# A change to a kernel

A Trainium2 kernel in raw Bass. Each change is traced through the code before it is run; then its result is given, and at the end why.

## The inputs

From the reference program:

~~~python
D_MODEL = 1024
BATCH = 1
SEQ = 256
DEPTH = 2
CHUNK = 64
N_MIXERS = 2
N_CONV_LAYERS = (DEPTH + 1) // 2
N_MLA_LAYERS = DEPTH // 2
D_FF = 2816
FFN_RES_WEIGHT = 0.5
CONV_WIDTH = 31
N_HEADS = 8
QK_NOPE = 128
QK_ROPE = 64
V_HEAD = 128
Q_LORA = 512
KV_LORA = 256
ROPE_THETA = 10000.0
Q_BLOCK = 128
RMS_EPS = 1e-6
POS_OFFSET_MAX = 65536
DEPTH_2 = 1
GRID_W = 64
CTX_LEN = 256
HG_HEADS = 4
HG_DK = 128
HG_DV = 128
HG_KEY = HG_HEADS * HG_DK
HG_VAL = HG_HEADS * HG_DV
HG_CHUNK = 64
ATT_HEADS = 8
ATT_KV_HEADS = 2
ATT_HEAD_DIM = 64
ATT_GROUPS = ATT_HEADS // ATT_KV_HEADS
ATT_Q = ATT_HEADS * ATT_HEAD_DIM
ATT_KV = ATT_KV_HEADS * ATT_HEAD_DIM
ROPE_AXIS_DIM = ATT_HEAD_DIM // 2
N_EXPERTS = 16
EC_CAPACITY_FACTOR = 2
EXPERT_FF = 1024
IN_SPLITS = (HG_KEY, HG_KEY, HG_KEY, HG_VAL, HG_VAL, ATT_Q, ATT_KV, ATT_KV, D_MODEL, D_MODEL)
IN_COLS = 3 * HG_KEY + 2 * HG_VAL + ATT_Q + 2 * ATT_KV + 2 * D_MODEL
N_MOD = 6
NORM_EPS = 1e-6
_drawn_inputs = setup_inputs
def setup_inputs(seed=0):
    out = dict(first_inputs(seed))
    for name, value in second_inputs(seed + 1).items():
        if name != "x":
            out[name + "_2"] = value
    return out
def setup_inputs(seed=0):
    import zlib
    import numpy as np
    out = dict(_drawn_inputs(seed))
    spreads = {}
    factors = {'ffn_norm1': 4.048,
     'mix_norm': 3.57,
     'ffn_norm2': 4.658,
     'conv_norm': 3.602,
     'mla_q_norm': 8.0,
     'mla_kv_norm': 8.0,
     'ctx_2': 4.542,
     'b_mod_2': 3.941,
     'norm2_g_2': 3.02,
     'hg_norm_g_2': 4.694,
     'q_norm_g_2': 8.0,
     'k_norm_g_2': 8.0}
    for name, (base, spread) in spreads.items():
        noise = np.random.default_rng([zlib.crc32(name.encode()), seed]).standard_normal(out[name].shape)
        drawn = base * np.exp(spread * noise) if base else spread * noise
        out[name] = __import__('jax').numpy.asarray(drawn.astype(out[name].dtype))
    for name, factor in factors.items():
        out[name] = (out[name] * factor).astype(out[name].dtype)
    return out
~~~

## The kernel

This version passes the check below. Parts that the changes do not touch are left out, as marked.

~~~python
from contextlib import ExitStack
import numpy as np
import concourse.bass as bass
from concourse import mybir
F32 = mybir.dt.float32
F32R = mybir.dt.float32r
I32 = mybir.dt.int32
U8 = mybir.dt.uint8
BF16 = mybir.dt.bfloat16
ALU = mybir.AluOpType
ACT = mybir.ActivationFunctionType
AX_X = mybir.AxisListType.X
P = 128
D = 1024
KD = D // P
T = 256
TT = T // P
# ... lines 18 to 21 left out
FF_CHUNK = 256
FF_STEPS = FF // FF_CHUNK
CONV_W = 31
# ... lines 25 to 33 left out
EXPERTS, CAP, EFF = 16, 32, 1024
LEVELS = [64, 32, 16, 8, 4, 2, 1]
ROUND_WIDE, ROUND_DIAG = len(LEVELS), len(LEVELS) + 1
ROUNDS = len(LEVELS) + 2
STREAM = [("ffn0", 33), ("pw1", 8), ("mod", 24), ("pw2", 4), ("ffn1", 33), ("ffn2", 33), ("mla_a", 4), ("uq", 4),
          ("ukv", 2), ("mla_o", 4), ("ffn3", 33), ("w_in", 21), ("branch", 4), ("w_out", 4), ("experts", 12 * EXPERTS)]
FIRST = {}
_at = 0
for _name, _n in STREAM:
    FIRST[_name] = _at
    _at += _n
SPLIT = ("ffn0", "pw1", "pw2", "ffn1", "ffn2", "ffn3")
# ... lines 46 to 49 left out
        for _s in range(_n):
            HALF[FIRST[_name] + _s] = 2 * len(HALF)
X_PIECES = {"ffn0": 4, "pw1": 2, "pw2": 2, "ffn1": 4, "ffn2": 4, "ffn3": 4}
X_BEFORE = {name: sum(list(X_PIECES.values())[:i]) for i, name in enumerate(X_PIECES)}
# ... lines 54 to 63 stand in the diff
ROWS_B = {"c_2": 0, "c_ctx_2": 8, "b_mod_2": 16, "norm1_g_2": 64, "norm2_g_2": 72, "hg_lb_logits_2": 80,
          "hg_norm_g_2": 96, "final_norm_g_2": 100}
N_ROWS_B = 108
CONST = {}
def constant_table():
    p = np.arange(P)
    parts = {
        "ident": np.eye(P),
# ... lines 72 to 74 left out
    def rotation(half):
        m = np.zeros((P, P))
        for col in range(P):
            if col % (2 * half) < half:
                m[col + half, col] = -1.0
            else:
                m[col - half, col] = 1.0
# ... lines 82 to 84 left out
    rows = np.repeat(np.arange(T // 64, dtype=np.float32), 64)
# ... lines 86 to 89 left out
    ang = np.where((d // axis_dim == 0)[:, None], rows[None, :], cols[None, :]).astype(np.float32)
# ... lines 91 to 115 left out
def build(nc, x, positions, ffn_norm1, ffn1_w1, ffn1_w3, ffn1_w2, mix_norm, ffn_norm2, ffn2_w1, ffn2_w3, ffn2_w2,
# ... lines 117 to 120 left out
    vectors_a = {"ffn_norm1": ffn_norm1, "mix_norm": mix_norm, "ffn_norm2": ffn_norm2, "conv_norm": conv_norm,
                 "mla_q_norm": mla_q_norm, "mla_kv_norm": mla_kv_norm, "final_norm": final_norm}
    vectors_b = {"c_2": c_2, "c_ctx_2": c_ctx_2, "b_mod_2": b_mod_2, "norm1_g_2": norm1_g_2, "norm2_g_2": norm2_g_2,
                 "hg_lb_logits_2": hg_lb_logits_2, "hg_norm_g_2": hg_norm_g_2, "final_norm_g_2": final_norm_g_2}
    def as_rows(a):
        names = " ".join("abc"[:len(a.shape)])
        flat = a if len(a.shape) == 1 else a.rearrange(f"{names} -> ({names})")
        return flat.rearrange("(r f) -> r f", f=P)
    with ExitStack() as ctx:
        def sb(name, shape, dt=F32):
            return ctx.enter_context(nc.sbuf_tensor(name, shape, dt))
        sems = {}
        def sem(name):
            if name not in sems:
                sems[name] = ctx.enter_context(nc.semaphore(name))
            return sems[name]
        ps = ctx.enter_context(nc.psum_tensor("banks", [P, 8, 512], F32))
        def banks(first, n):
            return ps[:, first:first + n, :].rearrange("p b c -> p (b c)")
# ... lines 140 to 144 left out
        rstd = sb("rstd", [P, 2 * T])
        consts = sb("consts", [P, CONSTANTS.shape[1]])
        mask = sb("mask", [P, len(LEVELS) + 1, P], U8)
        vec_a = sb("vec_a", [P, N_ROWS_A])
        vec_b = sb("vec_b", [P, N_ROWS_B])
        qk_gain = sb("qk_gain", [P, 2])
# ... lines 151 to 153 left out
        tok = sb("tok", [P, TT, D])
# ... lines 155 to 157 left out
        router = sb("router", [P, KD, EXPERTS])
        pos_i = sb("pos_i", [P, T], I32)
# ... lines 160 to 172 left out
        x_split = split_tensor("x_split", [P, 2, KD, T], LOW + HALF_BUFS * SLOT)
        hid_split = split_tensor("hid_split", [P, 2, 2, 2, T], LOW + HALF_BUFS * SLOT + 2 * KD * T)
        def const(name, rows=P):
            a, b = CONST[name]
            return consts[0:rows, a:b]
        ident, ones = const("ident"), const("ones")
# ... lines 179 to 192 left out
        rows_a, rows_b, rows_dw = r0.take(P, rows=N_ROWS_A), r0.take(P, rows=N_ROWS_B), r0.take(D, rows=CONV_W)
        mask_in = r0.take(len(LEVELS) + 1, P).bitcast(I32)
        r1 = Region()
        PAD = CONV_W - 1
        conv_in, conv_acc, glu_sig = r1.take(KD, PAD + T), r1.take(KD, T), r1.take(2, 2 * T)
# ... lines 198 to 255 left out
        def wait_free(sp, n, more=0):
            if n >= SLOTS:
                sp.wait_ge(slot_free, n - SLOTS + 1 + more)
        def wait_full(pe, n, more=0):
            pe.wait_ge(slot_full[n % SLOTS], 16 * (n // SLOTS + 1) + more)
        def wait_done(eng, n, more=0):
            if n in HALF:
                eng.wait_ge(half_done, HALF[n] + 2 + more)
            else:
                eng.wait_ge(slot_free, n + 1 + more)
# ... lines 266 to 286 left out
        def _(sp):
            def load(n, src, view, more=0):
                wait_free(sp, n, more)
                sp.dma_start(view, src).then_inc(slot_full[n % SLOTS], 16)
            def cols(n, w, first, width, k_tiles):
                load(n, w.rearrange("(k p) c -> p k c", p=P)[:, :, first:first + width],
# ... lines 293 to 298 stand in the diff
                def up(n, w, c, more):
                    wait_free(sp, n, more)
                    src = w.rearrange("(k p) (s c) -> s p k c", p=P, c=FF_CHUNK)[bass.ds(c, 1)]
                    sp.dma_start(slot(n).rearrange("p (k c) -> p k c", k=KD),
                                 src.rearrange("o p k c -> p (o k) c")).then_inc(slot_full[n % SLOTS], 16)
                def down(n, c, more):
                    wait_free(sp, n, more)
                    src = w2.rearrange("(s k p) c -> s p k c", p=P, k=2)[bass.ds(c, 1)]
                    sp.dma_start(slot(n).rearrange("p (k c) -> p k c", k=2),
# ... lines 308 to 313 stand in the diff
                    up(n, w1, c + 1, 0)
                    up(n + 1, w3, c + 1, 0)
                    down(n + 2, c, 0)
                with sp.Fori(0, (FF_STEPS - 1 - first) // 2) as i:
                    for j in range(first, first + 2):
# ... lines 319 to 324 left out
            for j in range(KD):
                cols(FIRST["pw1"] + j, conv_w_pw1[0], D * (j % 2) + 256 * (j // 2), 256, KD)
            for c in range(12):
                for half in range(2):
                    n = FIRST["mod"] + 2 * c + half
                    load(n, w_mod_2[0].rearrange("(k p) c -> p k c", p=P)[:, 4 * half:4 * half + 4, 512 * c:512 * c + 512],
                         slot(n).rearrange("p (k c) -> p k c", k=4))
            for j in range(4):
                cols(FIRST["pw2"] + j, conv_w_pw2[0], 256 * j, 256, KD)
# ... lines 334 to 354 left out
            def expert_slot(s, e, more=None):
                n = FIRST["experts"] + 12 * e + s
                view = slot(n).rearrange("p (k c) -> p k c", k=2)
                src = exp_tiles[s][e] if more is None else exp_tiles[s][e:][bass.ds(more, 1)].rearrange("o p k c -> p (o k) c")
                sp.dma_start(view, src).then_inc(slot_full[n % SLOTS], 16)
            for s in range(SLOTS):
                wait_free(sp, FIRST["experts"] + s)
                expert_slot(s, 0)
            sp.wait_ge(sem("merged_ready"), 1)
# ... lines 364 to 366 left out
            for s in range(SLOTS):
                sp.wait_ge(slot_free, FIRST["experts"] + s + 1)
                expert_slot(s, 1)
            with sp.Fori(0, EXPERTS - 2) as i:
                for s in range(12):
                    e, s = (1, s + 6) if s < 6 else (2, s - 6)
                    wait_free(sp, FIRST["experts"] + 12 * e + s, 12 * i)
                    expert_slot(s, e, i)
            for s in range(SLOTS, 12):
                wait_free(sp, FIRST["experts"] + 12 * (EXPERTS - 1) + s)
                expert_slot(s, EXPERTS - 1)
            for t in range(TT):
                sp.wait_ge(sem("rows_out"), 2 * t + 2)
                sp.dma_start(out[0].rearrange("(t p) d -> t p d", p=P)[t], tok[:, t, :]).then_inc(sem("stored"), 16)
            sp.wait_ge(sem("stored"), 16 * TT)
        @block.tensor
        def _(pe):
            mm = pe.matmul
            def done(ins):
                ins.then_inc(slot_free, 1)
# ... lines 387 to 398 left out
            pe.wait_ge(sem("consts_in"), 16)
            pe.wait_ge(sem("x_in"), 16)
            for k in range(KD):
# ... lines 402 to 414 stand in the diff
            x_in = xn[:, :, T:2 * T]
            def ffn(f):
                n0 = FIRST[f"ffn{f}"]
                steps = FF_STEPS * f
                def up(n, bank, more, first=False):
                    for o in range(2):
                        wait_split(n, o, more)
                        for k in range(KD):
                            if first and o == 0 and k % 2 == 0:
# ... lines 424 to 436 left out
                up(n0, 4, 0, first=True)
                sum_squares(f"ffn{f}", KD, T, 7)
                if f > 0:
                    pe.wait_ge(sem("h_updated"), 4 * UPDATES[f])
                for b in range(4):
                    mm(banks(b, 1), zero_w[:, 0:P], zero_w[:, :], start=True, stop=False, skip_group_check=True)
                up(n0 + 1, 6, 0)
                pe.wait_ge(sem("rstd_ready"), NORM[f"ffn{f}"])
# ... lines 445 to 459 left out
            def square_product(name, n_slots, src, bank0=0, k_tiles=KD, half_cols=256):
                for j in range(n_slots):
                    n = FIRST[name] + j
                    wait_full(pe, n)
                    per = half_cols // P
                    for o in range(per):
                        tile = j * per + o
                        for k in range(k_tiles):
                            last = mm(ps[:, bank0 + tile // 2, (tile % 2) * T:(tile % 2) * T + T],
                                      slot(n)[:, k * half_cols + o * P:k * half_cols + o * P + P], src[:, k, :],
                                      start=(k == 0), stop=(k == k_tiles - 1))
# ... lines 471 to 484 stand in the diff
                if j >= 4 and j % 2 == 0:
                    pe.wait_ge(sem("glu_ready"), j // 2 - 1)
                split_product(n, j % 4)
# ... lines 488 to 494 left out
            def tap(q):
# ... lines 496 to 500 left out
                mm(ps[:, 7, c:c + T], diag[:, q % DIAGS, :], conv_in[:, j, w:w + T], start=(w == 0),
                   stop=(w == CONV_W - 1)).then_inc(sem("diag_used"), 1)
            pe.wait_ge(sem("cond_ready"), 1)
            for c in range(12):
                if c >= 2:
                    pe.wait_ge(sem("mod_copied"), c - 1)
                for half in range(2):
                    n = FIRST["mod"] + 2 * c + half
                    wait_full(pe, n)
                    for j in range(4):
                        last = mm(ps[32 * j:32 * j + 32, 5 + c % 2, :], cond_pad[:, 4 * half + j, :],
                                  slot(n)[:, 512 * j:512 * j + 512], start=(half == 0), stop=(half == 1))
# ... lines 513 to 518 left out
            pe.wait_ge(sem("ctx_in"), 16)
            for k in range(KD):
                for t in range(TT):
                    last = pe.transpose(ps[:, k // 2, (k % 2) * T + t * P:(k % 2) * T + t * P + P],
                                        tok[:, t, k * P:k * P + P], ident)
            last.then_inc(sem("ctx_turned"), 1)
# ... lines 525 to 531 stand in the diff
            ffn(1)
            ffn(2)
            sum_squares("mla", KD, T, 4)
            pe.wait_ge(sem("xn_ready"), XN["mla"])
            for j in range(4):
                n = FIRST["mla_a"] + j
                wait_full(pe, n)
                for o in range(2):
                    for k in range(KD):
                        if j < 3:
                            last = mm(ps[:, j, o * T:o * T + T], slot(n)[:, k * 256 + o * P:k * 256 + o * P + P],
                                      x_in[:, k, :], start=(k == 0), stop=(k == KD - 1))
                        else:
                            last = mm(ps[64 * o:64 * o + 64, j, 0:T], slot(n)[:, k * ROPE:k * ROPE + ROPE],
                                      x_in[:, k, :], start=(k == 0), stop=(k == KD - 1))
                done(last)
            sum_squares("mla_q", 4, T, 4)
            sum_squares("mla_kv", 2, T, 7, 4)
            pe.wait_ge(sem("xn_ready"), XN["mla_kv"])
# ... lines 551 to 786 left out
            pe.wait_ge(sem("router_in"), 16)
# ... lines 788 to 822 left out
            def expert(more, e, take, first=False, final=False):
# ... lines 824 to 833 left out
                pe.wait_ge(sem("x_exp_taken"), 2 if first else 2 + KD)
# ... lines 835 to 851 left out
                for d in range(KD):
                    half = d // 4
# ... lines 854 to 857 left out
            def take_first(s):
                if s < SLOTS:
                    wait_full(pe, FIRST["experts"] + s)
                    return slot(FIRST["experts"] + s)
# ... lines 862 to 873 left out
            expert(0, 0, take_first, first=True)
            def take_later(s, more, e):
                n = FIRST["experts"] + 12 * e + s
# ... lines 877 to 881 left out
            sum_squares("final2", KD, T, 4)
            pe.wait_ge(sem("xn_ready"), XN["final2"])
            for t in range(TT):
                for k in range(KD):
                    last = pe.transpose(ps[:, 2 * t + k // 4, (k % 4) * P:(k % 4) * P + P], x_in[:, k, t * P:t * P + P], ident)
                    if k % 4 == 3:
                        last.then_inc(sem("out_turned"), 1)
# ... lines 889 to 915 stand in the diff
                act.wait_ge(sem("log_ready"), NORM[m])
                fn(rstd[:, region:region + n], std[:, region:region + n], ACT.Exp, scale=-0.5
                   ).then_inc(sem("rstd_ready"), 1)
            x_in = xn[:, :, T:2 * T]
            def split_hi(n, o, columns=True, more_halves=0, more_full=0):
# ... lines 921 to 927 left out
                fn(half_part(n, o, 0), half_slot(n, o, columns), ACT.Copy).then_inc(sem("half_hi"), 1)
# ... lines 929 to 931 left out
            def x_hi(norm):
                for g in range(2):
                    if g == 0:
                        act.wait_ge(sem("xn_half"), XN_HALF[norm])
                    else:
                        act.wait_ge(sem("xn_ready"), XN[norm])
                    fn(x_split[:, 0, 4 * g:4 * g + 4, :], x_in[:, 4 * g:4 * g + 4, :], ACT.Copy).then_inc(sem("x_hi"), 1)
            def ffn(f, gain):
# ... lines 940 to 942 left out
                for k in range(KD):
                    if k % 2 == 0 and f > 0:
                        act.wait_ge(sem("h_updated"), 4 * (UPDATES[f] - 1) + k // 2 + 1)
                    ins = fn(x_split[:, 0, k, :], h[:, k, :], ACT.Copy, scale=gain[:, k:k + 1])
                    if k % 2 == 1:
                        ins.then_inc(sem("x_hi"), 1)
                split_hi(n0 + 1, 0)
                square(h[:, :, :], 0, T)
# ... lines 951 to 955 left out
                def hidden_hi(c, more):
                    act.wait_ge(sem("hidden_ready"), steps + c + 1 + more)
                    fn(hid_split[:, c % 2, 0, :, :], hidden[:, c % 2, :, :], ACT.Copy).then_inc(sem("hid_hi"), 1)
# ... lines 959 to 970 left out
            def gains(name, layer):
                return vec_a[:, ROWS_A[name] + KD * layer:ROWS_A[name] + KD * layer + KD]
            def shift(m, c, half):
                act.wait_ge(sem("xn_ready"), XN[m])
                for k in range(KD):
# ... lines 976 to 986 stand in the diff
            act.wait_ge(sem("vectors_ready"), 1)
            fn(cond_pad[:, :, 0:2], vec_b[:, 0:2 * KD].rearrange("p (c k) -> p k c", c=2), ACT.Silu
               ).then_inc(sem("cond_ready"), 1)
            for i in range(KD // 2):
                if i < KD // 2 - 1:
                    split_hi_slot(FIRST["pw1"] + 2 * i + 2)
                    split_hi_slot(FIRST["pw1"] + 2 * i + 3)
                wait_done(act, FIRST["pw1"] + 2 * i + 1)
# ... lines 995 to 998 left out
            for c in range(12):
                for q in range(len(taps) * c // 12, len(taps) * (c + 1) // 12):
# ... lines 1001 to 1003 left out
                    fn(diag[:, q % DIAGS, :], ident, ACT.Copy, scale=w_dw[:, j, w:w + 1]).then_inc(sem("diag_ready"), 1)
# ... lines 1005 to 1007 left out
                fn(mod_rows[:, c % 2, :], ps[:, 5 + c % 2, :], ACT.Copy).then_inc(sem("mod_copied"), 1)
            split_hi_slot(FIRST["pw2"])
            split_hi_slot(FIRST["pw2"] + 1)
            act.wait_ge(sem("diag_used"), PE_TILES * CONV_W)
            fn(conv_acc[:, KD - PE_TILES:KD, :].rearrange("p k t -> p (k t)"), ps[:, 7, 0:PE_TILES * T], ACT.Copy
               ).then_inc(sem("taps_copied"), 1)
            act.wait_ge(sem("ctx_turned"), 1)
            fn(xn[:, :, 0:T], banks(0, 4).rearrange("p (k t) -> p k t", t=T), ACT.Copy).then_inc(sem("ctx_copied"), 1)
            square(banks(0, 4).rearrange("p (k t) -> p k t", t=T), 0, T)
            root("context", 4, D, region=T)
            act.wait_ge(sem("taps_copied"), 1)
            act.wait_ge(sem("conv_done"), KD - PE_TILES)
            square(conv_acc, 0, T)
            root("conv_out", 4, D)
            for g in range(2):
                if g == 0:
                    act.wait_ge(sem("xn_half"), XN_HALF["conv_out"])
                else:
                    act.wait_ge(sem("xn_ready"), XN["conv_out"])
                x_g = x_in[:, 4 * g:4 * g + 4, :]
                fn(x_split[:, 0, 4 * g:4 * g + 4, :], x_g, ACT.Silu)
                fn(x_g, x_g, ACT.Silu).then_inc(sem("x_hi"), 1)
            split_hi_slot(FIRST["pw2"] + 2)
            split_hi_slot(FIRST["pw2"] + 3)
            act.wait_ge(sem("floor_logits"), 1)
            fn(lb_tmp[:, 0:2], lb_tmp[:, 0:2], ACT.Exp).then_inc(sem("floor_exp"), 1)
# ... lines 1034 to 1041 stand in the diff
            fn(cos_t, turns, ACT.Sin).then_inc(sem("trig_ready"), 1)
            wait_done(act, FIRST["mla_a"] + 1)
            square(banks(0, 2).rearrange("p (k t) -> p k t", t=T), 0, T)
            wait_done(act, FIRST["mla_a"] + 2)
            square(banks(2, 1).rearrange("p (k t) -> p k t", t=T), 4, T)
            wait_done(act, FIRST["mla_a"] + 3)
            fn(rope_in[:, 4, :], ps[:, 3, 0:T], ACT.Copy)
            root("mla_q", 4, Q_LORA)
            root("mla_kv", 7, KV_LORA, region=T)
            for j in range(4):
                b = 5 if j % 2 == 0 else 0
                wait_done(act, FIRST["uq"] + j)
                fn(q_nope[:, 2 * j:2 * j + 2, :].rearrange("p a t -> p (a t)"), ps[:, b, :], ACT.Copy)
                fn(rope_in[:, j, :], ps[:, b + 1, 0:T], ACT.Copy).then_inc(sem("uq_taken"), 1)
            for j in range(2):
                wait_done(act, FIRST["ukv"] + j)
                fn(k_nope[:, 4 * j:4 * j + 4, :].rearrange("p a t -> p (a t)"), banks(0, 2), ACT.Copy)
                fn(v_tok[:, :, 4 * j:4 * j + 4, :].rearrange("p s a v -> p s (a v)"), ps[:, 2:4, :], ACT.Copy
# ... lines 1060 to 1068 left out
            def mla_copy(hd):
# ... lines 1070 to 1072 left out
                fn(mla_pt[:, hd % 2, :, :].rearrange("p b q -> p (b q)"), ps[:, 2 + hd % 2, 0:3 * P], ACT.Copy
                   ).then_inc(sem("mla_pt"), 1)
            for i in range(MLA_HEADS + 1):
                if i < MLA_HEADS:
                    mla_exp(i)
# ... lines 1078 to 1088 stand in the diff
                act.wait_ge(sem("decay_ready"), r + 1)
                d = decay[:, r % 2].rearrange("p d h t -> p (d h t)")
                fn(d, d, ACT.Exp).then_inc(sem("decay_exp"), 1)
            def taken(step):
# ... lines 1093 to 1100 left out
                if name == "q":
                    last = fn(hg_q[:, 2 * s:2 * s + 2, :].rearrange("p a t -> p (a t)"), one, ACT.Copy)
# ... lines 1103 to 1106 left out
                elif name == "i":
                    last = fn(hg_v[:, :, 256 * i:256 * i + 256].rearrange("p (b t) c -> p b t c", b=2),
                              two.rearrange("p b (t c) -> p b t c", c=256), ACT.Copy)
                elif name == "g":
                    last = fn(hg_gate[:, 2 * i:2 * i + 2, :].rearrange("p a t -> p (a t)"), one, ACT.Silu)
                elif name == "aq":
                    last = fn(att_q[:, 2 * i:2 * i + 2, :].rearrange("p a t -> p (a t)"), one, ACT.Copy)
                elif name == "ak":
                    last = fn(att_k, two, ACT.Copy)
                elif name == "av":
                    last = fn(att_v.rearrange("p b c -> p (b c)"), one, ACT.Copy)
# ... lines 1118 to 1139 left out
            fn(key_dec_t.rearrange("p d s c -> p (d s c)"), banks(0, 4), ACT.Copy).then_inc(sem("key_dec_t_ready"), 1)
            act.wait_ge(sem("state_product"), 1)
            fn(state0.rearrange("p d h v -> p (d h v)"), banks(4, 2), ACT.Copy).then_inc(sem("state_ready"), 1)
# ... lines 1143 to 1147 left out
            fn(o_sq.rearrange("p a t -> p (a t)"), banks(0, 2), ACT.Square).then_inc(sem("hg_sq_ready"), 1)
            act.wait_ge(sem("hg_sumsq"), 1)
            o_flat = o_hg.rearrange("p a t -> p (a t)")
            fn(o_flat, banks(2, 2), ACT.Ln, bias=eps_col[:, 0:1], scale=1.0 / P).then_inc(sem("hg_log"), 1)
# ... lines 1152 to 1154 left out
            fn(att_rinv, banks(4, 4), ACT.Ln, bias=eps_col[:, 0:1], scale=1.0 / ATT_HD).then_inc(sem("att_log"), 1)
# ... lines 1156 to 1166 left out
            def att_copy(u):
# ... lines 1168 to 1170 left out
                fn(att_pt[:, u % 2, :, :].rearrange("p k q -> p (k q)"), ps[:, 2 + u % 2, :], ACT.Copy
                   ).then_inc(sem("att_pt"), 1)
            for i in range(n_units + 1):
                if i < n_units:
                    att_exp(i)
                if i == LATER_UNIT + 1:
                    taken(EARLY + 3)
                if i >= 1:
# ... lines 1179 to 1186 stand in the diff
                last = fn(x_in[:, k, :], x_in[:, k, :], ACT.Identity, bias=mod[:, 3 * KD + k, 0:1])
            last.then_inc(sem("modulated"), 1)
            act.wait_ge(sem("logits_ready"), 1)
            fn(aff_e.rearrange("p t e -> p (t e)"), aff_e.rearrange("p t e -> p (t e)"), ACT.Exp).then_inc(sem("aff_exp"), 1)
            act.wait_ge(sem("rows_back"), 1)
            fn(tok[:, :, :].rearrange("p t d -> p (t d)"), banks(4, 4), ACT.Copy).then_inc(sem("rows_copied"), 1)
            def pick_of(more, e):
                fn(pick_cur, picks[:, TT:2 * TT, e:, :][:, :, bass.ds(more, 1), :].rearrange("p k o c -> p k (o c)"),
                   ACT.Copy).then_inc(sem("pick_cur_ready"), 1)
            def rows_of(more, e):
                fn(x_cur, x_exp[:, :, e * CAP:][:, :, bass.ds(more * CAP, CAP)], ACT.Copy).then_inc(sem("x_cur_ready"), 1)
            def spread_of(more, e):
                act.wait_ge(sem("spread_turned"), more + (e + 1))
                fn(spread_cur[0:64, :], ps[0:64, 7, T:2 * T], ACT.Copy).then_inc(sem("spread_cur_ready"), 1)
            def expert(more, first=False, final=False):
                n = FIRST["experts"]
                wait_done(act, n + 3, more * 12)
                fn(half_g[0:64, :], ps[64:128, 4, :], ACT.Copy).then_inc(sem("half_g_ready"), 1)
# ... lines 1205 to 1207 left out
                fn(half_u[0:64, :], ps[64:128, 5, :], ACT.Copy).then_inc(sem("half_u_ready"), 1)
# ... lines 1209 to 1211 left out
                fn(hid_t.rearrange("p (h c) s -> p h c s", h=2),
                   ps[:, 7, 0:256].rearrange("p (c h s) -> p h c s", c=4, h=2), ACT.Copy).then_inc(sem("hid_t_ready"), 1)
                if first:
                    for k in range(KD):
                        act.wait_ge(sem("x_exp_product"), 2 + k + 1)
                        fn(x_exp[:, k, FIRST_EXPERTS * CAP:], ps[:, 4 + k % 2, 0:(EXPERTS - FIRST_EXPERTS) * CAP], ACT.Copy
# ... lines 1218 to 1222 left out
                fn(half_y[0:64, :], ps[64:128, 6, :], ACT.Copy).then_inc(sem("half_y_ready"), 1)
# ... lines 1224 to 1228 left out
            for b in range(2):
                act.wait_ge(sem("x_exp_product"), b + 1)
                fn(x_exp[:, 4 * b:4 * b + 4, 0:FIRST_EXPERTS * CAP],
                   ps[:, 4 + b, :].rearrange("p (k c) -> p k c", k=4), ACT.Copy).then_inc(sem("x_exp_taken"), 1)
            act.wait_ge(sem("x_exp_taken"), 2)
            rows_of(0, 0)
            spread_of(0, 0)
            expert(0, first=True)
# ... lines 1237 to 1244 stand in the diff
                    act.wait_ge(sem("out_turned"), 2 * t + c + 1)
                    fn(tok[:, t, 512 * c:512 * c + 512], ps[:, 2 * t + c, :], ACT.Copy).then_inc(sem("rows_out"), 1)
        @block.vector
        def _(dve):
            steps = [0]
            def step(ins):
                ins.then_inc(sem("dve_step"), 1)
                steps[0] += 1
            def settle():
                dve.wait_ge(sem("dve_step"), steps[0])
            x_in = xn[:, :, T:2 * T]
# ... lines 1256 to 1263 stand in the diff
                for k in range(k_tiles):
                    last = dve.scalar_tensor_tensor(dst[:, k, :], src[:, k, :], gain[:, k:k + 1],
                                                    rstd[:, region:region + T], ALU.mult, ALU.mult)
                    if m in XN_HALF and k == 3:
                        last.then_inc(sem("xn_half"), 1)
                last.then_inc(sem("xn_ready"), 1)
            def x_lo(name):
                for g in range(2):
                    dve.wait_ge(sem("x_hi"), X_BEFORE[name] + g + 1)
                    hi, lo = (x_split[:, part, 4 * g:4 * g + 4, :] for part in range(2))
                    dve.tensor_tensor(lo, x_in[:, 4 * g:4 * g + 4, :], hi.bitcast(F32), ALU.subtract
                                      ).then_inc(sem("x_split_ready"), 1)
            def split_lo(n, o, columns=True, more_halves=0):
                dve.wait_ge(sem("half_hi"), HALF[n] + o + 1 + more_halves)
                ins = dve.tensor_tensor(half_part(n, o, 1), half_slot(n, o, columns), half_part(n, o, 0).bitcast(F32),
                                        ALU.subtract)
                ins.then_inc(sem("half_split") if o == 0 else slot_free, 1)
            def split_lo_slot(n, columns=True):
                for o in range(2):
# ... lines 1283 to 1289 stand in the diff
                        ins = dve.scalar_tensor_tensor(x_split[:, 1, k, :], h[:, k, :], after[1][:, k:k + 1],
                                                       x_split[:, 0, k, :].bitcast(F32), ALU.mult, ALU.subtract)
# ... lines 1292 to 1297 stand in the diff
                    if after is not None and piece >= 1:
                        lo(piece - 1)
                if after is not None:
                    lo(3)
            def ffn(f, after_slot=None, after=None):
# ... lines 1303 to 1305 left out
                dve.wait_ge(sem("rstd_ready"), NORM[f"ffn{f}"])
                scale = rstd[:, 0:T].unsqueeze(1).to_broadcast([P, 2, T])
# ... lines 1308 to 1336 left out
                if after_slot is not None:
                    split_lo_slot(after_slot)
                wait_done(dve, n0 + 32)
                update(0.5, after)
            split_lo_slot(FIRST["ffn0"])
            update(None, ("ffn0", gains("ffn_norm1", 0)))
# ... lines 1343 to 1359 stand in the diff
            def glu(pair):
                dve.wait_ge(sem("glu_sig_ready"), pair + 1)
                dve.tensor_tensor(conv_in[:, 2 * pair:2 * pair + 2, PAD:PAD + T],
# ... lines 1363 to 1365 left out
            def taps(pair, first, last):
                if first == 0:
# ... lines 1368 to 1370 left out
                for w in range(first, last):
                    for j in (2 * pair, 2 * pair + 1):
                        u = conv_in[:, j, w:w + T]
# ... lines 1374 to 1376 left out
                        else:
                            dve.wait_ge(sem("dve_step"), tap_done[j])
                            ins = dve.scalar_tensor_tensor(conv_acc[:, j, :], u, w_dw[:, j, w:w + 1],
                                                           conv_acc[:, j, :], ALU.mult, ALU.add)
                            if w < CONV_W - 1:
                                step(ins)
                                tap_done[j] = steps[0]
                            else:
                                ins.then_inc(sem("conv_done"), 1)
# ... lines 1386 to 1403 left out
            x_lo("pw2")
            split_lo_slot(FIRST["pw2"] + 2)
            split_lo_slot(FIRST["pw2"] + 3)
            r = ROWS_B["hg_lb_logits_2"]
# ... lines 1408 to 1422 left out
            bias = vec_b[:, ROWS_B["b_mod_2"]:ROWS_B["b_mod_2"] + 48].unsqueeze(2).to_broadcast([P, 48, 2])
            step(dve.tensor_tensor(mod[:, :, :], ps[:, 4, T:T + 96].rearrange("p (f c) -> p f c", c=2), bias, ALU.add))
            settle()
            for i, (first, c, g) in enumerate(((KD, 0, "norm1_g_2"), (KD, 1, "norm1_g_2"), (4 * KD, 0, "norm2_g_2"))):
                ins = dve.scalar_tensor_tensor(gain_mod[:, i, :], mod[:, first:first + KD, c], 1.0,
                                               vec_b[:, ROWS_B[g]:ROWS_B[g] + KD], ALU.add, ALU.mult)
                ins.then_inc(sem("mod_ready"), 1)
            dve.wait_ge(sem("mod_ready"), 3)
            dve.wait_ge(sem("mod_ready"), 3)
# ... lines 1432 to 1439 stand in the diff
            step(dve.tensor_copy(pos_f, pos_i[:, :]))
            settle()
            step(dve.tensor_scalar(ang, pos_f, const("inv_freq"), None, ALU.mult))
# ... lines 1443 to 1456 left out
            dve.wait_ge(sem("h_updated"), 4 * 4)
            normed("mla", x_in, h[:, :, :], gains("mix_norm", 1))
            latent_ps = banks(0, 3).rearrange("p (k t) -> p k t", t=T)
            r = ROWS_A["mla_q_norm"]
            normed("mla_q", latent_n[:, 0:4, :], latent_ps[:, 0:4, :], vec_a[:, r:r + 4])
            normed("mla_kv", latent_n[:, 4:6, :], latent_ps[:, 4:6, :], vec_a[:, r + 4:r + 6], region=T)
# ... lines 1463 to 1468 left out
            turned = banks(5, 3)[:, 0:5 * T].rearrange("p (a t) -> p a t", t=T)
# ... lines 1470 to 1492 left out
            for i in range(MLA_HEADS + 2):
                if i < MLA_HEADS:
                    mla_max(i)
                if i < MLA_HEADS:
# ... lines 1497 to 1509 stand in the diff
            for dr, (key, log) in enumerate(((key_f, log_f), (key_b, log_b))):
                dve.wait_ge(sem("proj_taken"), 4 + 2 * dr)
                for hd in range(HG_HEADS):
                    step(dve.tensor_scalar(key[:, hd, :], key[:, hd, :], floor[:, 1, dr, hd:hd + 1], None, ALU.mult))
            for dr, log in enumerate((log_f, log_b)):
# ... lines 1515 to 1603 left out
            dve.wait_ge(sem("gains_in"), 64)
# ... lines 1605 to 1620 left out
            step(dve.tensor_tensor(sq[:, 0:4, :], banks(4, 2).rearrange("p (a t) -> p a t", t=T), sin_q, ALU.mult))
            step(dve.tensor_tensor(sq[:, 4:6, :], banks(6, 1).rearrange("p (a t) -> p a t", t=T), sin_k, ALU.mult))
# ... lines 1623 to 1640 left out
            for br, gate in ((0, gate_a), (1, gate_b)):
                for j in range(2):
                    wait_done(dve, FIRST["branch"] + 2 * br + j)
                    o = (merged if br == 0 else gate_b)[:, 4 * j:4 * j + 4, :]
                    dve.tensor_tensor(o, banks(2 * j, 2).rearrange("p (a t) -> p a t", t=T), gate[:, 4 * j:4 * j + 4, :],
# ... lines 1646 to 1653 stand in the diff
                    last.then_inc(sem("h_updated"), 1)
            dve.wait_ge(sem("h_updated"), 4 * 7)
            normed("experts", x_in, h[:, :, :], gain_mod[:, 2, :])
            dve.wait_ge(sem("router_scores"), 1)
# ... lines 1658 to 1672 left out
            src, other = aff_t, (work_a, work_b)
            for i in range(CAP // 8):
                settle()
                step(dve.max(top8[E16, :], src[E16, :]))
                settle()
                dst = other[i % 2]
                step(dve.match_replace(dst[E16, :], top8[E16, :], src[E16, :], -1.0))
                src = dst
# ... lines 1681 to 1710 left out
            for k in range(KD):
                last = dve.scalar_tensor_tensor(h[:, k, :], ps[:, k // 2, (k % 2) * T:(k % 2) * T + T],
                                                mod[:, 5 * KD + k, 0:1], h[:, k, :], ALU.mult, ALU.add)
                if k % 2 == 1:
                    last.then_inc(sem("h_updated"), 1)
            dve.wait_ge(sem("h_updated"), 4 * 8)
# ... lines 1717 to 1736 left out
~~~

## The check

Each version is built for the chip and then run in the instruction-level simulator with its race detector on. The run must end, and the outputs must be finite and agree with the reference within bounds. A version can fail by a data race, a semaphore race, a deadlock, NaN or inf, wrong values, a read of memory that it has not written, or a refusal by the build. The simulator fills memory that was never written with NaN and refuses most reads of bytes that still belong to an earlier tile.

## Change 1, to the kernel above

~~~diff
--- before.py
+++ after.py
@@ -54,10 +54,13 @@
 NORMS = ("ffn0", "conv_in", "context", "conv_out", "ffn1", "ffn2", "mla", "mla_q", "mla_kv", "ffn3", "final1", "tokens",
          "experts", "final2")
 NORM = {name: i + 1 for i, name in enumerate(NORMS)}
-NORMED = ("conv_in", "conv_out", "context", "mla", "mla_q", "mla_kv", "final1", "tokens", "experts", "final2")
+SQ_PIECES = {name: 4 if name in ("conv_in", "mla", "final1", "tokens", "experts", "final2") else 1 for name in NORMS}
+SQ_BEFORE = {name: sum(SQ_PIECES[m] for m in NORMS[:i]) for i, name in enumerate(NORMS)}
+NORMED = ("conv_in", "conv_out", "context", "mla", "mla_q", "mla_kv", "tokens", "experts", "final2")
 XN = {name: i + 1 for i, name in enumerate(NORMED)}
 XN_HALF = {"conv_in": 1, "conv_out": 2}
 UPDATES = {0: 0, 1: 2, 2: 3, 3: 5}
+ROWS_FIRST = 32
 ROWS_A = {"ffn_norm1": 0, "mix_norm": 16, "ffn_norm2": 32, "conv_norm": 48, "mla_q_norm": 56, "mla_kv_norm": 60,
           "final_norm": 62}
 N_ROWS_A = 70
@@ -293,6 +296,26 @@
                      slot(n)[:, 0:k_tiles * width].rearrange("p (k c) -> p k c", k=k_tiles))
             sp.dma_start(consts[:, :], constants).then_inc(sem("consts_in"), 16)
             sp.dma_start(tok[:, :, :], x[0].rearrange("(t p) d -> p t d", p=P)).then_inc(sem("x_in"), 16)
+            def rows_in(names):
+                for name, rows, row, a in names:
+                    src = as_rows(a)
+                    sp.dma_start(rows[row:row + src.shape[0], :], src
+                                 ).then_inc(sem("first_gains_in" if row < ROWS_FIRST and rows is rows_a else "rows_in"), 16)
+            vectors = [(name, rows_a, row, vectors_a[name]) for name, row in ROWS_A.items()] + \
+                      [(name, rows_b, row, vectors_b[name]) for name, row in ROWS_B.items()]
+            rows_in(vectors[:2])
+            def small_inputs():
+                rows_in(vectors[2:])
+                sp.dma_start(rows_dw, conv_w_dw[0]).then_inc(sem("rows_in"), 16)
+                for j, g in enumerate((q_norm_g_2, k_norm_g_2)):
+                    for half in range(2):
+                        sp.dma_start(qk_gain[64 * half:64 * half + 64, j:j + 1], g.rearrange("a d -> d a")
+                                     ).then_inc(sem("gains_in"), 16)
+                sp.dma_start(mask_in, masks).then_inc(sem("masks_in"), 16)
+                sp.dma_start(router[:, :, :], w_router_2[0].rearrange("(k p) e -> p k e", p=P)).then_inc(sem("router_in"), 16)
+                sp.dma_start(pos_i[:, :], positions.partition_broadcast(P)).then_inc(sem("positions_in"), 16)
+                sp.wait_ge(sem("x_turned"), 4)
+                sp.dma_start(tok[:, :, :], ctx_2[0].rearrange("(t p) d -> p t d", p=P)).then_inc(sem("ctx_in"), 16)
             def ffn(f):
                 n0 = FIRST[f"ffn{f}"]
                 w1, w3, w2 = w_ffn[f]
@@ -308,6 +331,8 @@
                                  src.rearrange("o p k c -> p (o k) c")).then_inc(slot_full[n % SLOTS], 16)
                 up(n0, w1, 0, 0)
                 up(n0 + 1, w3, 0, 0)
+                if f == 0:
+                    small_inputs()
                 first = 2 if f == 0 else 0
                 for c in range(first):
                     n = n0 + 2 + 3 * c
@@ -402,13 +427,16 @@
                 for t in range(TT):
                     last = pe.transpose(ps[:, 2 + k // 2, (k % 2) * T + t * P:(k % 2) * T + t * P + P],
                                         tok[:, t, k * P:k * P + P], ident)
-            last.then_inc(sem("x_turned"), 1)
-            pe.wait_ge(sem("first_gain_in"), 16)
-            pe.transpose(ps[:, 0, 0:2 * KD], rows_a[0:2 * KD, :], ident[0:2 * KD, 0:2 * KD]
-                         ).then_inc(sem("first_gain_turned"), 1)
+                if k % 2 == 1:
+                    last.then_inc(sem("x_turned"), 1)
+            pe.wait_ge(sem("first_gains_in"), 32)
+            pe.transpose(ps[:, 0, 0:ROWS_FIRST], rows_a[0:ROWS_FIRST, :], ident[0:ROWS_FIRST, 0:ROWS_FIRST]
+                         ).then_inc(sem("first_gains_turned"), 1)
             def sum_squares(m, k_tiles, n, bank, first=0):
-                pe.wait_ge(sem("squares_ready"), NORM[m])
+                per = k_tiles // SQ_PIECES[m]
                 for k in range(k_tiles):
+                    if k % per == 0:
+                        pe.wait_ge(sem("squares_ready"), SQ_BEFORE[m] + k // per + 1)
                     last = mm(ps[:, bank, 0:n], ones[:, 0:P], squares[:, first + k, 0:n],
                               start=(k == 0), stop=(k == k_tiles - 1))
                 last.then_inc(sem("sumsq_ready"), 1)
@@ -471,14 +499,14 @@
                     done(last)
             pe.wait_ge(sem("gains_ready"), 1)
             ffn(0)
-            pe.wait_ge(sem("rows_in"), 16 * (len(ROWS_A) - 1 + len(ROWS_B) + 1))
+            sum_squares("conv_in", KD, T, 4)
+            pe.wait_ge(sem("rows_in"), 16 * (len(ROWS_A) - 2 + len(ROWS_B) + 1))
             pe.transpose(ps[:, 5, 0:N_ROWS_B], rows_b, ident[0:N_ROWS_B, 0:N_ROWS_B])
             pe.transpose(ps[:, 5, N_ROWS_B:N_ROWS_B + N_ROWS_A], rows_a, ident[0:N_ROWS_A, 0:N_ROWS_A])
             for k in range(KD):
                 last = pe.transpose(ps[:, 6, k * CONV_W:(k + 1) * CONV_W], rows_dw[:, k * P:k * P + P],
                                     ident[0:CONV_W, 0:CONV_W])
             last.then_inc(sem("rows_turned"), 1)
-            sum_squares("conv_in", KD, T, 4)
             wait_x("pw1")
             for j in range(KD):
                 n = FIRST["pw1"] + j
@@ -525,7 +553,7 @@
             sum_squares("context", KD, T, 4)
             sum_squares("conv_out", KD, T, 4)
             wait_x("pw2")
-            pe.wait_ge(sem("squares_ready"), NORM["context"])
+            pe.wait_ge(sem("squares_ready"), SQ_BEFORE["context"] + 1)
             for j in range(4):
                 split_product(FIRST["pw2"] + j, j)
             pe.wait_ge(sem("mod_ready"), 3)
@@ -889,27 +917,20 @@
         @block.scalar
         def _(act):
             fn = act.activation
-            for rows, table, inputs in ((rows_a, ROWS_A, vectors_a), (rows_b, ROWS_B, vectors_b)):
-                for name, first in table.items():
-                    src = as_rows(inputs[name])
-                    act.dma_start(rows[first:first + src.shape[0], :], src
-                                  ).then_inc(sem("first_gain_in" if name == "ffn_norm1" else "rows_in"), 16)
-            act.dma_start(rows_dw, conv_w_dw[0]).then_inc(sem("rows_in"), 16)
-            for j, g in enumerate((q_norm_g_2, k_norm_g_2)):
-                for half in range(2):
-                    act.dma_start(qk_gain[64 * half:64 * half + 64, j:j + 1], g.rearrange("a d -> d a")
-                                  ).then_inc(sem("gains_in"), 16)
-            act.dma_start(mask_in, masks).then_inc(sem("masks_in"), 16)
-            act.dma_start(router[:, :, :], w_router_2[0].rearrange("(k p) e -> p k e", p=P)).then_inc(sem("router_in"), 16)
-            act.dma_start(pos_i[:, :], positions.partition_broadcast(P)).then_inc(sem("positions_in"), 16)
-            act.wait_ge(sem("x_turned"), 1)
-            fn(h[:, :, :].rearrange("p k t -> p (k t)"), banks(2, 4), ACT.Copy).then_inc(sem("h_loaded"), 1)
-            act.dma_start(tok[:, :, :], ctx_2[0].rearrange("(t p) d -> p t d", p=P)).then_inc(sem("ctx_in"), 16)
+            for piece in range(4):
+                act.wait_ge(sem("x_turned"), piece + 1)
+                fn(h[:, 2 * piece:2 * piece + 2, :].rearrange("p k t -> p (k t)"), ps[:, 2 + piece, :], ACT.Copy
+                   ).then_inc(sem("h_loaded"), 1)
             act.wait_ge(sem("gains_ready"), 1)
             def square(src, first, n):
                 k_tiles = src.shape[1]
                 fn(squares[:, first:first + k_tiles, 0:n], src, ACT.Square).then_inc(sem("squares_ready"), 1)
+            def square_pieces(count, before):
+                for piece in range(4):
+                    act.wait_ge(sem(count), before + piece + 1)
+                    square(h[:, 2 * piece:2 * piece + 2, :], 2 * piece, T)
             def root(m, bank, dim, region=0, n=T):
+                act.preload_act_table_set("natural_log_exp_and_others")
                 act.wait_ge(sem("sumsq_ready"), NORM[m])
                 fn(std[:, region:region + n], ps[:, bank, 0:n], ACT.Ln, bias=eps_col[:, 0:1],
                    scale=1.0 / dim).then_inc(sem("log_ready"), 1)
@@ -976,11 +997,10 @@
                     o = xn[:, k, half * T:half * T + T]
                     last = fn(o, o, ACT.Identity, bias=mod[:, k, c:c + 1])
                 last.then_inc(sem("modulated"), 1)
-            act.wait_ge(sem("h_loaded"), 1)
+            act.wait_ge(sem("h_loaded"), 4)
             ffn(0, gains("ffn_norm1", 0))
             split_hi_slot(FIRST["pw1"])
-            act.wait_ge(sem("h_updated"), 4 * 1)
-            square(h[:, :, :], 0, T)
+            square_pieces("h_updated", 0)
             split_hi_slot(FIRST["pw1"] + 1)
             root("conv_in", 4, D)
             x_hi("conv_in")
@@ -1034,8 +1054,7 @@
             shift("context", 1, 0)
             ffn(1, gains("ffn_norm2", 0))
             ffn(2, gains("ffn_norm1", 1))
-            act.wait_ge(sem("h_updated"), 4 * 4)
-            square(h[:, :, :], 0, T)
+            square_pieces("h_updated", 4 * 3)
             root("mla", 4, D)
             act.wait_ge(sem("angles_ready"), 1)
             fn(sin_t, ang, ACT.Sin).then_inc(sem("trig_ready"), 1)
@@ -1078,11 +1097,9 @@
                 if i >= 1:
                     mla_copy(i - 1)
             ffn(3, gains("ffn_norm2", 1))
-            act.wait_ge(sem("h_updated"), 4 * 6)
-            square(h[:, :, :], 0, T)
+            square_pieces("h_updated", 4 * 5)
             root("final1", 4, D)
-            act.wait_ge(sem("xn_ready"), XN["final1"])
-            square(h[:, :, :], 0, T)
+            square_pieces("h_normed", 0)
             root("tokens", 6, D)
             shift("tokens", 0, 1)
             def decay_exp(r):
@@ -1179,8 +1196,7 @@
                     att_copy(i - 1)
             act.wait_ge(sem("att_out"), n_units)
             fn(o_att.rearrange("p a t -> p (a t)"), banks(4, 2), ACT.Copy).then_inc(sem("o_att_ready"), 1)
-            act.wait_ge(sem("h_updated"), 4 * 7)
-            square(h[:, :, :], 0, T)
+            square_pieces("h_updated", 4 * 6)
             root("experts", 0, D)
             act.wait_ge(sem("xn_ready"), XN["experts"])
             for k in range(KD):
@@ -1237,8 +1253,7 @@
             with act.Fori(1, EXPERTS - 1) as e:
                 expert(e)
             expert(EXPERTS - 1, final=True)
-            act.wait_ge(sem("h_updated"), 4 * 8)
-            square(h[:, :, :], 0, T)
+            square_pieces("h_updated", 4 * 7)
             root("final2", 4, D)
             for t in range(TT):
                 for c in range(2):
@@ -1256,8 +1271,8 @@
             dve.memset(cond_pad, 0.0).then_inc(sem("pad_cleared"), 1)
             step(dve.memset(zero_w[:, :], 0.0))
             dve.memset(eps_col[:, :], EPS).then_inc(sem("eps_set"), 1)
-            dve.wait_ge(sem("first_gain_turned"), 1)
-            dve.tensor_copy(vec_a[:, 0:2 * KD], ps[:, 0, 0:2 * KD]).then_inc(sem("gains_ready"), 1)
+            dve.wait_ge(sem("first_gains_turned"), 1)
+            dve.tensor_copy(vec_a[:, 0:ROWS_FIRST], ps[:, 0, 0:ROWS_FIRST]).then_inc(sem("gains_ready"), 1)
             def normed(m, dst, src, gain, region=0):
                 dve.wait_ge(sem("rstd_ready"), NORM[m])
                 k_tiles = dst.shape[1]
@@ -1283,7 +1298,7 @@
                     split_lo(n, o, columns)
             def gains(name, layer=0):
                 return vec_a[:, ROWS_A[name] + KD * layer:ROWS_A[name] + KD * layer + KD]
-            def update(factor, after):
+            def update(factor, after, slots=None):
                 def lo(piece):
                     dve.wait_ge(sem("x_hi"), X_BEFORE[after[0]] + piece + 1)
                     for k in (2 * piece, 2 * piece + 1):
@@ -1292,6 +1307,8 @@
                     ins.then_inc(sem("x_split_ready"), 1)
                 for piece in range(4):
                     if factor is not None:
+                        if slots is not None:
+                            wait_done(dve, slots + piece)
                         hp = h[:, 2 * piece:2 * piece + 2, :].rearrange("p k t -> p (k t)")
                         dve.scalar_tensor_tensor(hp, ps[:, piece, :], factor, hp, ALU.mult, ALU.add
                                                  ).then_inc(sem("h_updated"), 1)
@@ -1343,17 +1360,17 @@
             ffn(0, after_slot=FIRST["pw1"])
             dve.wait_ge(sem("h_updated"), 4 * 1)
             split_lo_slot(FIRST["pw1"] + 1)
+            normed("conv_in", x_in, h[:, :, :], gains("mix_norm", 0))
+            x_lo("pw1")
             dve.wait_ge(sem("rows_turned"), 1)
             step(dve.tensor_copy(vec_b[:, :], ps[:, 5, 0:N_ROWS_B]))
-            step(dve.tensor_copy(vec_a[:, 2 * KD:N_ROWS_A], ps[:, 5, N_ROWS_B + 2 * KD:N_ROWS_B + N_ROWS_A]))
+            step(dve.tensor_copy(vec_a[:, ROWS_FIRST:N_ROWS_A], ps[:, 5, N_ROWS_B + ROWS_FIRST:N_ROWS_B + N_ROWS_A]))
             dve.tensor_copy(w_dw[:, :, :].rearrange("p k w -> p (k w)"), ps[:, 6, 0:KD * CONV_W]
                             ).then_inc(sem("vectors_ready"), 1)
             dve.wait_ge(sem("masks_in"), 16)
             step(dve.tensor_copy(mask[:, :, :], mask_in))
             settle()
             step(dve.memset(conv_in[:, :, 0:PAD], 0.0))
-            normed("conv_in", x_in, h[:, :, :], gains("mix_norm", 0))
-            x_lo("pw1")
             split_lo_slot(FIRST["pw1"] + 2)
             split_lo_slot(FIRST["pw1"] + 3)
             tap_done = {}
@@ -1432,8 +1449,7 @@
             dve.wait_ge(sem("ctx_copied"), 1)
             normed("context", xn[:, :, 0:T], xn[:, :, 0:T], gain_mod[:, 1, :], region=T)
             split_lo_slot(FIRST["ffn1"])
-            wait_done(dve, FIRST["pw2"] + 3)
-            update(1.0, ("ffn1", gains("ffn_norm2", 0)))
+            update(1.0, ("ffn1", gains("ffn_norm2", 0)), FIRST["pw2"])
             ffn(1, after_slot=FIRST["ffn2"], after=("ffn2", gains("ffn_norm1", 1)))
             ffn(2)
             dve.wait_ge(sem("positions_in"), 16)
@@ -1497,13 +1513,17 @@
                     mla_norm(i)
                 if i >= 2:
                     mla_take(i - 2)
-            wait_done(dve, FIRST["mla_o"] + 3)
+            update(1.0, ("ffn3", gains("ffn_norm2", 1)), FIRST["mla_o"])
             split_lo_slot(FIRST["ffn3"])
-            update(1.0, ("ffn3", gains("ffn_norm2", 1)))
             ffn(3)
             dve.wait_ge(sem("h_updated"), 4 * 6)
-            normed("final1", h[:, :, :], h[:, :, :], gains("final_norm"))
-            dve.wait_ge(sem("xn_ready"), XN["final1"])
+            dve.wait_ge(sem("rstd_ready"), NORM["final1"])
+            for k in range(KD):
+                ins = dve.scalar_tensor_tensor(h[:, k, :], h[:, k, :], gains("final_norm")[:, k:k + 1], rstd[:, 0:T],
+                                               ALU.mult, ALU.mult)
+                if k % 2 == 1:
+                    ins.then_inc(sem("h_normed"), 1)
+            dve.wait_ge(sem("h_normed"), 4)
             normed("tokens", x_in, h[:, :, :], gain_mod[:, 0, :])
             step(dve.memset(pre_x[:, :, :, 0:1], 0.0))
             step(dve.memset(pre_c[:, :, :, 0:1], 0.0))
@@ -1646,8 +1666,9 @@
                                       ALU.mult).then_inc(sem("branch_taken"), 1)
             dve.wait_ge(sem("branch_taken"), 4)
             dve.tensor_tensor(merged, merged, gate_b, ALU.add).then_inc(sem("merged_ready"), 1)
-            wait_done(dve, FIRST["w_out"] + 3)
             for k in range(KD):
+                if k % 2 == 0:
+                    wait_done(dve, FIRST["w_out"] + k // 2)
                 last = dve.scalar_tensor_tensor(h[:, k, :], ps[:, 4 + k // 2, (k % 2) * T:(k % 2) * T + T],
                                                 mod[:, 2 * KD + k, 0:1], h[:, k, :], ALU.mult, ALU.add)
                 if k % 2 == 1:
~~~

### Trace

1. The diff, hunk by hunk.
- Constants: `SQ_PIECES`/`SQ_BEFORE` added, "final1" leaves `NORMED`, `ROWS_FIRST = 32`.
- SP: the small DMAs come from ACT's queue. `rows_in(vectors[:2])` goes early, and `small_inputs()` follows the first two ffn0 loads.
- PE: `x_turned` counts 4, the first gain transpose is 32 wide in bank 0, and `sum_squares` waits per piece.
- PE: conv_in's sum (bank 4) precedes the row transposes (banks 5, 6). The wait before pw2 is renumbered.
- ACT: `h_loaded` in 4 pieces, `square_pieces`, a table preload in `root`.
- DVE: a 32-column gain copy, `update(..., slots)`, conv_in's norm before the row copies, pw2 and mla_o updates per slot, `h_normed`, w_out update per slot.

2. Do the row DMA counts match? `vectors[:2]` is ffn_norm1 (rows 0 to 15) and mix_norm (16 to 31), both in `rows_a` below 32, so `first_gains_in` reaches 32. `rows_in` gets 5 + 8 + 1 = 14 increments of 16, and the wait is 16 * (7 - 2 + 8 + 1) = 224. rows_b entries below 32 are excluded by `rows is rows_a`. Equal.

3. Can SP hang at `sp.wait_ge(sem("x_turned"), 4)`? PE's transposes need `consts_in` and `x_in`, both issued earlier on SP. The increments come at k = 1, 3, 5, 7. The ctx DMA overwrites `tok` only after the fourth. No cycle.

4. The h load: ACT reads bank 2 + piece after piece + 1 while PE writes a later bank. ACT waits for `h_loaded` 4 before ffn(0), and DVE reads h only after `x_hi`. Separate banks and a covering wait.

5. Square counts: ffn0 1, conv_in 2 to 5, context 6, conv_out 7, ffn1 8, ffn2 9, mla 10 to 13, mla_q 14, mla_kv 15, ffn3 16, final1 17 to 20, tokens 21 to 24, experts 25 to 28, final2 29 to 32. mla_q's square is one increment for four tiles, and mla_kv's is one for two. For conv_in, per = 8 / 4 = 2, so k = 0 waits for 2 and k = 6 for 5. PE's wait before pw2 is `SQ_BEFORE["context"] + 1` = 6. Overwriting `squares` follows the earlier `root`'s wait on `sumsq_ready`. The numbering holds.

6. h_updated bases: ffn0 gives 1 to 4, pw2 5 to 8, ffn1 9 to 12, ffn2 13 to 16, mla_o 17 to 20, ffn3 21 to 24, w_out 25 to 28, experts 29 to 32. The bases 0, 12, 20, 24, 28 agree.

7. conv_in's norm now runs before `rows_turned`. It reads `vec_a` columns 16 to 23, written by the first gain copy. x_lo("pw1") may let PE start pw1 in banks 0 to 3 while DVE reads banks 5 and 6, which are different banks. `memset(conv_in)` still follows the mask copy and `settle()`. ACT's glu_sig begins 4336 words into r1. The start of r0 stands in left-out lines, so overlap with `mask_in` is not shown.

8. final1: `h_normed` rises at k = 1, 3, 5, 7. ACT squares each pair afterwards. The tokens root rewrites rstd only after all four squares, which need `h_normed` 4, the last read of rstd. Ordered.

9. w_out by piece: `square_product` puts tile j * 2 + o in bank 4 + j if bank0 is 4, and `done(last)` stands inside the j loop. DVE at k = 0 waits for slot 0 and reads bank 4 while PE writes bank 5. The bank for the experts' sum is 0, free since `branch_taken`. Order holds as far as the calls are printed. For mla_o the producer is left out. Its update is followed by `split_lo_slot(FIRST["ffn3"])`, so DVE's increment of `slot_free` stays behind PE's four.

10. pw2 by piece. PE runs `split_product(FIRST["pw2"] + j, j)` for j = 0 to 3, each over the shared operand `x_split`, which "pw2" filled. Before the change, `wait_done(dve, FIRST["pw2"] + 3)` preceded every `h_updated` of this update. Now `wait_done(dve, slots + piece)` at piece 0 waits only for `half_done` >= HALF[pw2] + 2. DVE then updates h tiles 0 and 1 from bank 0 and raises `h_updated` to 5. Bank 0 itself is finished, but what does 5 release?

11. ACT's ffn(1) has `act.wait_ge(sem("h_updated"), 4 * (UPDATES[f] - 1) + k // 2 + 1)`. With UPDATES[1] = 2 and k = 0 that is 5. It then writes `x_split[:, 0, k, :]` with h times the ffn_norm2 gain. pw2's slots 1 to 3 still read `x_split[:, 0, 0, :]`. The wait used to mean that all four products had ended, and now it means one.

12. Does another ACT wait cover PE's last pw2 read? shift("context") waits for `xn_ready`, which DVE's norm gives without pw2's product. Lines 940 to 942 may split ffn1's first slot and wait for a free half buffer. Passing code issues `split_hi_slot(FIRST["pw2"])` and `split_hi_slot(FIRST["pw2"] + 1)`, four halves, before ACT writes pw2's x_hi, which PE needs. With fewer than four buffers that would hang, so there are at least four. Splitting ffn1's second half (index H + 1) then demands at most `half_done` >= H - 2, with H the count after pw2. That is pw2 slots 0 to 2. Slot 3's two halves remain unordered with ACT's write.

13. DVE's side: after piece 1, lo(0) waits for `x_hi` and writes `x_split[:, 1, 0:2, :]`. Its own waits cover pw2 slots 0 and 1 only, and ACT's half-buffer wait adds at most slot 2. PE's slot 3 product also reads the low part. The Trainium skill's architecture page says that engines run in parallel and synchronize only through semaphores, so queue position gives nothing here. The same hazard is absent at ffn2, where the update waits for the last down slot, and at mla_o, which is not in `SPLIT` and does not read `x_split`.

14. The preload in `root` names `natural_log_exp_and_others`. The Trainium skill's page on activation LUTs lists that set with both exp and ln, which suits the two functions. The builder's method itself is not shown, and no refusal follows from the printed lines.

15. Weighing. Counts, banks and the moved DMAs close. The open fault is the write of `x_split` for ffn1 against PE's pw2 reads. The removed wait was the only printed order, and half-buffer recycling cannot cover slot 3. Wrong values could follow, but the race detector should report the unordered accesses first. The remaining doubt is a covering wait in lines 940 to 942. The forecast is a data race in SBUF.

Verdict before the run: it fails with a data race (chance of passing: 14 in 100).

### Result

The version failed with a data race.

~~~text
RaceCondition: Single-core race (core 0)
WRITE(x_split_50) without proper synchronization with prior op READ(x_split_50) which is PE instruction #2424, but this WRITE is only synchronized with PE instructions through #2397.
Prior Instruction I-2125 :  PE Matmult out=[dt.float32@banks_set+1792:[[4096, 128], [1, 256]]] in=[dt.float32r@x_split_50_set:[[4096, 128], [1, 256]], dt.float32r@w_split_49_set+3072:[[8192, 128], [1, 128]]] start_tensor_calc=False stop_tensor_calc=False tile_size=(128, 128) tile_position=(0, 0) 
Current Instruction I-5851 : ACT Activation wait:S[h_updated]>=5 out=[dt.float32r@x_split_50_set:[[4096, 128], [1, 256]]] in=[dt.float32@h_set:[[2048, 128], [1, 256]], 0, dt.float32@vec_a_set+32:[[70, 128], [1, 1]], 0] func=ActivationFunctionType.Copy 
  Fi
~~~

## Trying a fix

Steps 10 to 13 found this fault. Activation I-5851, held only by `h_updated` >= 5, writes `x_split_50`, while PE #2424 (I-2125) reads its first tile and only #2397 is covered. The repair must put ACT's first write, and through `x_hi` DVE's low write, behind pw2's fourth product.

~~~diff
--- before.py
+++ after.py
@@ -963,4 +963,6 @@
                 split_hi_slot(n0)
                 for k in range(KD):
+                    if k == 0 and f == 1:
+                        wait_done(act, FIRST["pw2"] + 3)
                     if k % 2 == 0 and f > 0:
                         act.wait_ge(sem("h_updated"), 4 * (UPDATES[f] - 1) + k // 2 + 1)
~~~

ACT now waits for all of pw2's halves before it overwrites the shared operand, and DVE's low part follows ACT through `x_hi`. PE's pw2 products need nothing that ACT issues later, so no cycle arises. The updates of h keep their per-slot waits. The main risk is a second fault that this one hid: mla_o's operand or the moved `mask_in` may share memory through left-out region lines. A pass is more likely than not. Chance of passing: 72 in 100.

The patched version passed the check.

In the passing run the race detector found no unordered access where ACT takes over `x_split`; the patched version was not run on a chip. The patch cures the fault. It gives up ACT's early copies into `x_split`. DVE's first two per-slot updates can still run before the wait ends, but pieces 2 and 3 follow `lo(0)`, hence ACT's copy.

## Why change 1 failed

The rule, from the code: a write that reuses a buffer which another engine reads must be ordered after that engine's last read, through the count it waits for or through another wait; the end of the product whose bank was taken is not enough. Before the change `wait_done(dve, FIRST["pw2"] + 3)` stood ahead of every `h_updated` of this update, so all four products had ended before ACT could write. The Trainium skill's architecture page calls unsynced concurrent access to one memory a real hazard, so a chip could multiply slot 3 with ffn1's operand; not run.

The trace in hindsight. The verdict before the run was right. Step 11 decided it, with step 10's count of 5, and step 12 correctly left slot 3's halves uncovered. Step 12 rested on the left-out lines 940 to 942 and inferred the number of half buffers; the message settles that no hidden wait reaches the read it names. Step 13's second overwrite, DVE's `lo(0)` into the low part, is not named by the message and is likely real. The patched version orders that write too, through `x_hi`. Steps 7, 9 and 14 left doubts about the overlap with `mask_in`, the bank of the w_out product and the table preload; the patched version keeps those lines, so the simulator accepts them, and nothing about a chip follows.

To carry over. When one wait for the last product is split into waits per output bank, list what the early count releases on other engines. Check whether the later products still read a shared input operand that is then overwritten.
